# A change to a kernel

A Trainium2 kernel in Tile. Each change is traced through the code before it is run; then its result is given, and at the end why.

## The inputs

From the reference program:

~~~python
D_MODEL = 1024
BATCH = 1
SEQ = 256
DEPTH = 2
CTX_LEN = 256
GRID_W = 64
EPS = 1e-6
BR_WIDTH = D_MODEL // 2
N_BRANCH = 3
DA_SUB = 64
DA_VDIM = 2 * DA_SUB
DA_HEADS = BR_WIDTH // DA_VDIM
DA_QK = DA_HEADS * 2 * DA_SUB
BLOCK_Q = 128
ROPE_BASE = 10000.0
ROPE_NF = DA_SUB // 4
HY_WIDTH = BR_WIDTH
HY_SHORT = 3
HY_BANDS = 16
HY_EMB = 1 + 2 * HY_BANDS
HY_HIDDEN = 64
HY_TARGET = 1e-2
HY_FAST_DECAY = 0.3
HY_SLOW_DECAY = 1.5
HY_MIN_DECAY = math.log(HY_TARGET) / HY_SLOW_DECAY
HY_MAX_DECAY = math.log(HY_TARGET) / HY_FAST_DECAY
GM_WIDTH = BR_WIDTH
GM_GROUPS = 8
GM_CHUNK = 128
COL_K = 0
COL_V = COL_K + DA_QK
COL_Q = COL_V + BR_WIDTH
COL_GA = COL_Q + DA_QK
COL_HY = COL_GA + BR_WIDTH
COL_GB = COL_HY + 3 * HY_WIDTH
COL_GM = COL_GB + BR_WIDTH
COL_GC = COL_GM + 2 * GM_WIDTH
COL_MG = COL_GC + BR_WIDTH
COL_END = COL_MG + N_BRANCH * D_MODEL
DEPTH_2 = 1
HEAD_DIM = 64
ROPE_DIM = HEAD_DIM // 4
ROPE_THETA = 500000.0
NORM_EPS = 1e-6
ATTN_SCALE = HEAD_DIM ** -0.5
def setup_inputs(seed=0):
    out = dict(first_inputs(seed))
    for name, value in second_inputs(seed + 1).items():
        if name != "x":
            out[name + "_2"] = value
    return out
def setup_inputs(seed=0):
    import zlib
    import numpy as np
    out = dict(_drawn_inputs(seed))
    spreads = {}
    factors = {'ada_b': 2.77,
     'da_lambda': 6.628,
     'da_subln': 5.5,
     'hy_short_b': 3.892,
     'gm_ln_g': 8.0,
     'gm_ln_b': 8.0,
     'gm_bs': 3.044,
     'nsa_q_gain_2': 6.534,
     'nsa_kc_gain_2': 8.0,
     'nsa_ks_gain_2': 8.0,
     'nsa_kw_gain_2': 8.0,
     'nsa_pe_k_2': 8.0,
     'nsa_pe_v_2': 3.997,
     'moba_q_gain_2': 6.482,
     'moba_k_gain_2': 7.4,
     'g_ple_2': 3.849}
    for name, (base, spread) in spreads.items():
        noise = np.random.default_rng([zlib.crc32(name.encode()), seed]).standard_normal(out[name].shape)
        drawn = base * np.exp(spread * noise) if base else spread * noise
        out[name] = __import__('jax').numpy.asarray(drawn.astype(out[name].dtype))
    for name, factor in factors.items():
        out[name] = (out[name] * factor).astype(out[name].dtype)
    return out
~~~

## The kernel

This version passes the check below. Parts that the changes do not touch are left out, as marked.

~~~python
import math
from contextlib import ExitStack
import concourse.bass as bass
import concourse.tile as tile
from concourse import mybir
F32 = mybir.dt.float32
F32R = mybir.dt.float32r
I32 = mybir.dt.int32
AF = mybir.ActivationFunctionType
OP = mybir.AluOpType
AX = mybir.AxisListType
PSUM = bass.MemoryType.PSUM
EPS = 1e-6
NEG = -1.0e30
MAGIC = 12582912.0
INV2PI = 0.15915494309189535
C1 = 6.28125
C2 = 0.0019340515136718750
# ... lines 19 to 24 stand in the diff
        self.ctx, self.tc, self.nc, self.a, self.out = ctx, tc, tc.nc, a, out
        self._dbg = dbg
        self.n = 0
    def dbg(self, name, ap):
        if self._dbg is not None:
            self._dbg(name, ap)
    def nm(self, s):
        self.n += 1
        return f"{s}_{self.n}"
    def pool(self, name, bufs, psum=False, ctx=None):
        kw = dict(space=PSUM) if psum else {}
        return (ctx or self.ctx).enter_context(self.tc.tile_pool(name=name, bufs=bufs, **kw))
    def bank(self, w=512):
        return self.psm.tile([128, 512], F32, name=self.nm("pm"), tag="m")
    def gbank(self):
        return self.psg.tile([128, 512], F32, name=self.nm("pg"), tag="g")
    def tf(self, tag="tf"):
        return self.scr.tile([128, 512], F32, name=self.nm(tag), tag=tag, bufs=3 if tag == "tf" else 2)
    def col(self, n, tag="col"):
        return self.cols.tile([128, n], F32, name=self.nm(tag), tag=f"{tag}{n}")
    def mm(self, out, l, r, start=True, stop=True):
        self.nc.tensor.matmul(out, l, r, start=start, stop=stop)
# ... lines 47 to 49 left out
    def unit(self, ap, ku):
        nc = self.nc
        t = [p.tile([128, 1024], d, name=self.nm(n), tag=n)
             for p, d, n in ((self.wraw, F32, "raw"), (self.whi, F32R, "hi"), (self.wlo, F32R, "lo"))]
        n = ap.shape[-1]
        raw, hi, lo = [v[:, :n] for v in t]
        nc.sync.dma_start(raw, ap)
        nc.scalar.copy(hi, raw)
        nc.vector.tensor_tensor(lo, raw, hi.bitcast(F32), op=OP.subtract)
        return [v.rearrange("p (k c) -> p k c", k=ku) for v in (hi, lo)]
    def part_a(self, u, k0, f, op, T, o, first, last):
# ... lines 61 to 63 left out
        for k in range(ku):
            xh, xl = op(k0 + k)
            self.mm(o, hi[:, k, w], xh[:, :T], first and k == 0, False)
            self.mm(o, hi[:, k, w], xl[:, :T], False, False)
            self.mm(o, lo[:, k, w], xh[:, :T], False, last and k == ku - 1)
# ... lines 69 to 87 left out
    def part_b(self, u, k0, op, t, o, first, last, w=slice(0, 512)):
# ... lines 89 to 91 left out
        for k in range(ku):
            xh, xl = op(k0 + k)
            self.mm(o, xh[:, ts], hi[:, k, w], first and k == 0, False)
            self.mm(o, xh[:, ts], lo[:, k, w], False, False)
            self.mm(o, xl[:, ts], hi[:, k, w], False, last and k == ku - 1)
# ... lines 97 to 128 left out
    def hT_tile(self, xn, tcol, A, B, hTh, hTl):
        nc = self.nc
        for kh in range(2):
            ps = self.bank().rearrange("p (k t) -> p k t", k=4)
            for k in range(4):
                kk = kh * 4 + k
                nc.tensor.transpose(ps[:, k], xn[:, kk * 128:kk * 128 + 128], self.ident)
            tf = self.tf().rearrange("p (k t) -> p k t", k=4)
            if B is None:
                nc.vector.tensor_tensor(tf, ps, A[:, kh * 4:kh * 4 + 4].unsqueeze(2).to_broadcast([128, 4, 128]),
                                        op=OP.mult)
            else:
                for k in range(4):
                    kk = kh * 4 + k
                    nc.vector.tensor_scalar(tf[:, k], ps[:, k], A[:, kk:kk + 1], B[:, kk:kk + 1],
                                            op0=OP.mult, op1=OP.add)
            ks = slice(kh * 4, kh * 4 + 4)
            self.split(hTh[:, ks, tcol:tcol + 128], hTl[:, ks, tcol:tcol + 128], tf)
    def trans4(self, src, hi, lo):
        nc = self.nc
        ps = self.bank().rearrange("p (k t) -> p k t", k=4)
        for k in range(4):
            nc.tensor.transpose(ps[:, k], src[:, k * 128:k * 128 + 128], self.ident)
# ... lines 152 to 154 left out
            self.split(hi, lo, ps)
    def sin_red(self, out, a, n, shift=0.0, p=128):
        nc = self.nc
        k, r = self.tf()[:p, :n], self.tf()[:p, :n]
        if shift:
            nc.vector.tensor_scalar(r, a, shift, None, op0=OP.add)
            a = r
        nc.vector.tensor_scalar(k, a, INV2PI, MAGIC, op0=OP.mult, op1=OP.add)
        nc.vector.tensor_scalar(k, k, MAGIC, None, op0=OP.subtract)
        nc.vector.scalar_tensor_tensor(r, k, -C1, a, op0=OP.mult, op1=OP.add)
        nc.vector.scalar_tensor_tensor(r, k, -C2, r, op0=OP.mult, op1=OP.add)
        nc.vector.scalar_tensor_tensor(r, k, -C3, r, op0=OP.mult, op1=OP.add)
        nc.vector.tensor_scalar(r, r, PI_CLAMP, -PI_CLAMP, op0=OP.min, op1=OP.max)
        nc.scalar.activation(out, r, AF.Sin)
    def load_const(self, name, shape, dt=F32, pool=None, tag=None):
# ... lines 170 to 186 stand in the diff
        for q in range(4):
            self.mm(p2[:, q], rows[:, q * 128:q * 128 + 128], self.sel2)
        b = self.ada_b[:, l, ch * 4:ch * 4 + 4]
        nc.vector.tensor_tensor(self.mc[l][:, ch * 4:ch * 4 + 4, :], p2, b.unsqueeze(2).to_broadcast([128, 4, 2]),
                                op=OP.add)
    def mod_ab(self, l, kh):
        nc = self.nc
        ks = slice(kh * 4, kh * 4 + 4)
        for s in range(2):
            nc.vector.scalar_tensor_tensor(self.A[l][:, s, ks], self.mc[l][:, 8 + kh * 4:12 + kh * 4, s], 1.0,
                                           self.npre[:, l, ks], op0=OP.add, op1=OP.mult)
            nc.vector.tensor_copy(self.B[l][:, s, ks], self.mc[l][:, kh * 4:kh * 4 + 4, s])
    def gg_tile(self, l, s, g):
        nc = self.nc
        gc = self.col(8, "gcol")
        nc.vector.scalar_tensor_tensor(gc, self.mc[l][:, 16:24, s], 0.5, self.npost[:, l, :], op0=OP.mult, op1=OP.mult)
        for n in range(2):
            d = self.tf().rearrange("p (k t) -> p k t", k=4)
            nc.vector.tensor_tensor(d, self.ident.unsqueeze(1).to_broadcast([128, 4, 128]),
                                    gc[:, n * 4:n * 4 + 4].unsqueeze(2).to_broadcast([128, 4, 128]), op=OP.mult)
            ps = self.bank()
            self.mm(ps, self.ones, d.rearrange("p k t -> p (k t)"))
            nc.scalar.copy(g[:, n * 512:n * 512 + 512], ps)
    def filter_load(self, l):
        nc = self.nc
        f = self.filt
        s1, s2, s3, s4 = [self.slab(f"f{i}").rearrange("p a b -> p (a b)") for i in range(4)]
# ... lines 214 to 227 left out
        fc = f.tile([64, 4], F32, name=self.nm("ffc"), tag="ffc")
        nc.sync.dma_start(fc, self.a["hy_f_cols"][l])
        return w1, w2, w3, zT, hs, fc, eo, CS, dec, sqs
    def hyena_filter(self, l, ld):
# ... lines 232 to 235 left out
        for i, w in enumerate((w1, w2)):
            ps = self.bank()[:64, :256]
            self.mm(ps, w, src)
# ... lines 239 to 243 left out
        tcol = self.load_const("t0mask", [128, 2], pool=f)
        for t in range(2):
            h0 = self.bank()
            h1 = self.bank()
            self.mm(h0, src[:, t * 128:t * 128 + 128], w3[:, :512])
            self.mm(h1, src[:, t * 128:t * 128 + 128], w3[:, 512:])
# ... lines 250 to 257 left out
        for c in range(4):
            for t in range(2):
                self.mm(nps[:, 2 * c:2 * c + 2], sqs[:, t, c * 128:c * 128 + 128], self.ones[:, :2], t == 0, t == 1)
        ssq = self.col(4, "hss")
        nc.vector.tensor_copy(ssq, nps[:, :8].rearrange("p (c i) -> p c i", i=2)[:, :, 0])
        rr = f.tile([128, 4], F32, name=self.nm("rr"), tag="rr")
        self.rpow(rr, ssq)
        nc.vector.tensor_scalar(rr, rr, 1.0 / 256.0, None, op0=OP.mult)
        K = self.slab("hyK")
        for i in range(2):
            for fi in range(2):
                ps = self.bank()
                for t in range(2):
                    self.mm(ps, CS[:, t, i, fi * 128:fi * 128 + 128], eo[:, t, i], t == 0, t == 1)
                nc.scalar.copy(K[:, 2 * i + fi], ps)
        return K, rr
    def slab(self, name, dt=F32, T=None):
        return self.slabs.tile([128, 4, self.T], dt, name=self.nm(name), tag="slab")
    def short(self, ps, l, idx, o, nseg):
        nc = self.nc
        w = self.hsw[:, l]
        T = nseg * 256
        nc.scalar.activation(o, ps[:, :T], AF.Identity, bias=self.hsb[:, l, idx:idx + 1], scale=w[:, 1, idx:idx + 1])
        pv = ps[:, :T].rearrange("p (s t) -> p s t", s=nseg)
        ov = o.rearrange("p (s t) -> p s t", s=nseg)
        nc.vector.scalar_tensor_tensor(ov[:, :, 1:], pv[:, :, :255], w[:, 0, idx:idx + 1], ov[:, :, 1:],
                                       op0=OP.mult, op1=OP.add)
        nc.vector.scalar_tensor_tensor(ov[:, :, :255], pv[:, :, 1:], w[:, 2, idx:idx + 1], ov[:, :, :255],
                                       op0=OP.mult, op1=OP.add)
    def silu2(self, out, ps):
# ... lines 288 to 293 stand in the diff
        res = {}
        for name, idx in (("X1", 1), ("HV", 2), ("X0", 0)):
            bs = self.gemm_a(self.a["w_in"][l][W1CH[name]], op, T)
            s = self.slab("hy" + name)
            for b, f0, nf in bs:
                for i in range(nf):
                    f = f0 + i
                    self.short(b[:, i * T:i * T + T], l, idx * 4 + f, s[:, f, :T], nst)
# ... lines 302 to 310 stand in the diff
        nc = self.nc
        T = nst * 256
        C4 = self.C4
        PQ = []
        for s in range(nst):
            uT = self.slab("uT")
            for t in range(2):
                ps = self.bank().rearrange("p (k t) -> p k t", k=4)
                for f in range(4):
                    c0 = s * 256 + t * 128
                    nc.tensor.transpose(ps[:, f], u[:, f, c0:c0 + 128], self.ident)
                nc.scalar.copy(uT[:, t], ps.rearrange("p k t -> p (k t)"))
            pq = self.slab("pq")
            for fi in range(2):
                uc, uS = self.bank(), self.bank()
                for i, b in enumerate((uc, uS)):
                    for t in range(2):
                        self.mm(b, C4[:, t, i, fi * 128:fi * 128 + 128], uT[:, t], t == 0, t == 1)
# ... lines 329 to 339 left out
        for c in range(4):
            y = self.bank()
            for s in range(nst):
                for i in range(2):
                    for fi in range(2):
                        self.mm(y[:, s * 256:s * 256 + 256], PQ[s][:, 2 * i + fi, c * 128:c * 128 + 128],
                                C4[:, fi, i, :], i == 0 and fi == 0, i == 1 and fi == 1)
            t1 = self.tf()[:, :T]
            nc.scalar.activation(t1, y[:, :T], AF.Identity, bias=0.0, scale=rr[:, c:c + 1])
            nc.vector.scalar_tensor_tensor(t1, u[:, c, :T], self.hyb[:, l, c:c + 1], t1, op0=OP.mult, op1=OP.add)
            nc.vector.tensor_tensor(x0[:, c, :T], t1, x0[:, c, :T], op=OP.mult)
        return x0
    def rope1(self, out, ps, t):
# ... lines 353 to 355 left out
        cs = self.rope[:, t, 0].unsqueeze(1).to_broadcast([128, 8, 64])
        sn = self.rope[:, t, 1].rearrange("p (a h f) -> p a h f", a=2, h=2)
        tmp = self.tf()
        tv = tmp.rearrange("p (g a h f) -> p g a h f", g=8, a=2, h=2)
        nc.vector.tensor_tensor(out.rearrange("p (g d) -> p g d", g=8), ps.rearrange("p (g d) -> p g d", g=8), cs,
# ... lines 361 to 365 left out
    def qk_chunk(self, l, name, tiles, op, dst):
        nc = self.nc
        bs = self.gemm_b(self.a["w_in"][l][W1CH[name]], op, tiles)
        for t, b in zip(tiles, bs):
            r = self.tf()
            if t < 2:
                self.rope1(r, b, t)
# ... lines 373 to 375 left out
    def lam(self, l):
# ... lines 377 to 383 left out
        nc.vector.tensor_reduce(s, pr, axis=AX.X, op=OP.add)
        e = self.col(2, "lame")
        nc.scalar.activation(e, s, AF.Exp)
        li = 0.8 - 0.6 * math.exp(-0.3 * l)
        nl = self.c1.tile([128, 1], F32, name=self.nm("nlam"), tag=f"nlam{l}")
        nc.vector.tensor_tensor(nl, e[:, 1:2], e[:, 0:1], op=OP.subtract)
        nc.vector.tensor_scalar(nl, nl, li, None, op0=OP.subtract)
        sub = self.c1.tile([128, 1], F32, name=self.nm("sub"), tag=f"sub{l}")
# ... lines 392 to 394 left out
    def diff_tile(self, qt, kT, v, keys, qT, nl, yT):
# ... lines 396 to 401 left out
        for h in range(4):
# ... lines 403 to 405 left out
            p = self.att.tile([128, 2, 512], F32, name=self.nm("p"), tag="p")
            for m in range(2):
                r = slice(64 * m, 64 * m + 64)
                self.mm(sb[m][:, :KN], qT[r, h, qt * 128:qt * 128 + 128], kT[r, h, k0:k0 + KN])
                nc.vector.tensor_reduce(mx[:, m:m + 1], sb[m][:, :KN], axis=AX.X, op=OP.max)
# ... lines 411 to 423 left out
            for k in range(nk):
                nc.tensor.transpose(tp[:, k], w[:, k * 128:k * 128 + 128], self.ident)
            wT = self.att.tile([128, 4, 128], F32, name=self.nm("wT"), tag="wT")
            nc.scalar.copy(wT[:, :nk], tp[:, :nk])
            o = sb[1][:, :128]
            for k in range(nk):
                self.mm(o, wT[:, k], v[:, k0 // 128 + k, h * 128:h * 128 + 128], k == 0, k == nk - 1)
            jk = self.att.tile([128, 128], F32, name=self.nm("aj"), tag="aj")
# ... lines 432 to 440 left out
    def gmlp(self, l, tiles, op):
# ... lines 442 to 444 left out
        gsl = self.slab("gconst")
# ... lines 446 to 448 left out
            nc.sync.dma_start(lng[:, i], bass.AP(tensor=ap.tensor, offset=ap.offset + l * 512, ap=[[0, 128], [1, 512]]))
        wsT = gsl[:, 2:4].rearrange("p a (g q) -> p (a g) q", g=4)
        nc.sync.dma_start(wsT, self.a["gm_wsT"][l])
        v = self.slab("gv")
        bs = self.gemm_b(win[W1CH["GV"]], op, tiles)
        for t, b in zip(tiles, bs):
            sm = self.col(1, "gsm")
            vv = v[:, t]
            nc.scalar.activation(vv, b, AF.Gelu, accum_out=sm)
            mu = self.col(1, "gmu")
            nc.vector.tensor_scalar(mu, sm, -1.0 / 512.0, None, op0=OP.mult)
            nc.vector.tensor_scalar(vv, vv, mu, None, op0=OP.add)
            sv = self.col(1, "gsv")
            jk = self.tf()
            nc.scalar.activation(jk, vv, AF.Square, accum_out=sv)
            r = self.rstd_from(sv, 1.0 / 512.0)
            nc.vector.scalar_tensor_tensor(vv, vv, r, lng[:, 0], op0=OP.mult, op1=OP.mult)
            nc.vector.tensor_tensor(vv, vv, lng[:, 1], op=OP.add)
        u = self.slab("gu")
        bs = self.gemm_b(win[W1CH["GU"]], op, tiles)
        for t, b in zip(tiles, bs):
            nc.scalar.activation(u[:, t], b, AF.Gelu)
        for g in range(8):
            ps = self.bank()[:, :n * 64].rearrange("p (t d) -> p t d", t=n)
            gs = slice(g * 64, g * 64 + 64)
            self.mm(ps, wsT[:, g, :], v[:, :n, gs])
            nc.vector.scalar_tensor_tensor(u[:, :n, gs], ps, self.gbs[:, l, g:g + 1], u[:, :n, gs],
                                           op0=OP.add, op1=OP.mult)
        yT = self.slab("ycT")
        for t in tiles:
            self.trans4(u[:, t], yT[:, :, t * 128:t * 128 + 128], None)
        return yT
    def gate(self, ap, op, T, yT, sc):
        nc = self.nc
        gh, gl = self.slab("gh", F32R), self.slab("gl", F32R)
        for b, f0, nf in self.gemm_a(ap, op, T):
            fs = slice(f0, f0 + nf)
            g = self.tf("w")
            self.silu2(g, b)
# ... lines 488 to 491 left out
    def sel_chunk(self, ap, op, T):
        sel = self.slab("sel")
# ... lines 494 to 496 left out
    def up_chunk(self, ap, gop, T, sel, acc, outhl):
# ... lines 498 to 500 left out
        if first:
            acc = self.slab("acc")
# ... lines 503 to 506 left out
                                           op0=OP.add, op1=OP.mult)
            if first:
                continue
            nc.vector.tensor_tensor(acc[:, fs, :T], acc[:, fs, :T], t1, op=OP.add)
            if outhl is not None:
                self.split(outhl[0][:, fs, :T], outhl[1][:, fs, :T], acc[:, fs, :T])
        return acc
    def block1(self, x1):
        nc, a = self.nc, self.a
        self.mc = [self.c1.tile([128, 24, 2], F32, name=f"mc{l}") for l in range(2)]
        self.A = [self.c1.tile([128, 2, 8], F32, name=f"modA{l}") for l in range(2)]
        self.B = [self.c1.tile([128, 2, 8], F32, name=f"modB{l}") for l in range(2)]
        xin = [a["x"], a["ctx"]]
        xs = []
        for s in range(2):
# ... lines 522 to 529 stand in the diff
        nc.scalar.activation(th, c1, AF.Tanh, scale=0.5)
        nc.vector.tensor_scalar(th, th, 0.5, 0.5, op0=OP.mult, op1=OP.add)
        nc.vector.tensor_tensor(self.cs[:, :, 0:2], c1, th, op=OP.mult)
        for s in range(2):
            for t in range(2):
                r = self.row_rstd(xs[s][:, t])
                nc.vector.tensor_scalar(xs[s][:, t], xs[s][:, t], r, None, op0=OP.mult)
# ... lines 537 to 542 stand in the diff
            self.mod_ab(0, kh)
            for k in range(kh * 4, kh * 4 + 4):
                ps = self.gbank() if kh == 0 else self.bank()
                for s in range(2):
                    for t in range(2):
                        c0 = s * 256 + t * 128
                        nc.tensor.transpose(ps[:, c0:c0 + 128], xs[s][:, t, k * 128:k * 128 + 128], self.ident)
                tf = self.tf()
                for s in range(2):
                    sl = slice(s * 256, s * 256 + 256)
                    if s == 0:
                        nc.vector.tensor_scalar(tf[:, sl], ps[:, sl], self.A[0][:, s, k:k + 1],
                                                self.B[0][:, s, k:k + 1], op0=OP.mult, op1=OP.add)
                    else:
                        nc.scalar.activation(tf[:, sl], ps[:, sl], AF.Identity, bias=self.B[0][:, s, k:k + 1],
                                             scale=self.A[0][:, s, k:k + 1])
                self.split(hTh[:, k], hTl[:, k], tf)
        filt = self.hyena_filter(0, fl)
        def wide(s):
            return s.rearrange("p a b -> p (a b)").rearrange("p (t d) -> p t d", t=2)
        for l in range(2):
            nst = 2 if l == 0 else 1
            tiles = [0, 1, 2, 3][:2 * nst]
            T = 256 * nst
            def op(k, hTh=hTh, hTl=hTl):
                return hTh[:, k], hTl[:, k]
            win = a["w_in"][l]
            if l == 0:
                K, rr = filt
                bg = [lambda p=p: self.mod_chunk(*p) for p in
                      ((0, 4), (0, 5), (1, 0), (1, 2), (1, 1), (1, 3), (1, 4), (1, 5))]
            u, x0 = self.hyena_in(l, nst, op, bg if l == 0 else [])
            if l == 1:
                K, rr = self.hyena_filter(l, self.filter_load(l))
            yb = self.hyena_core(l, nst, u, x0, K, rr)
            nl, sub = self.lam(l)
            yc = self.gmlp(l, tiles, op)
            kT, v = self.slab("kT"), self.slab("v")
            self.qk_chunk(l, "K", [0, 1, 2, 3], op, kT)
            for t, b in enumerate(self.gemm_b(win[W1CH["V"]], op, [0, 1, 2, 3])):
                nc.scalar.copy(v[:, t], b)
            qT = self.slab("qT")
            self.qk_chunk(l, "Q", tiles, op, qT)
            ya = self.slab("yaT")
            for t in tiles:
                self.diff_tile(t, kT, v, (0, 512) if t < 2 else (256, 256), qT, nl, ya)
            accs = [None, None]
            outs = []
            for bi, (gn, yT, sc) in ((1, ("GB", yb, 0.5)), (2, ("GC", yc, 0.5)), (0, ("GA", ya, sub))):
                gop = self.gate(win[W1CH[gn]], op, T, yT, sc)
                for n in range(2):
                    sel = self.sel_chunk(win[W1CH["MG"] + bi * 2 + n], op, T)
                    hl = None
                    if bi == 0:
                        hl = (self.slab("oh", F32R), self.slab("ol", F32R))
                        outs.append(hl)
                    accs[n] = self.up_chunk(a["w_branch"][l, bi, n], gop, T, sel, accs[n], hl)
            if l == 0:
                for kh in range(2):
                    self.mod_ab(1, kh)
            def oop(k, outs=outs):
                h = outs[k // 4]
                return h[0][:, k % 4], h[1][:, k % 4]
            ggs = self.slab("gg").rearrange("p a b -> p (a b)").rearrange("p (s n) -> p s n", s=2)
            for s in range(nst):
                self.gg_tile(l, s, ggs[:, s])
            raw0 = self.slab("raw0")
            ss = self.col(8, "oss")
            bs = self.gemm_b(a["w_out"][l, 0], oop, tiles)
            for t, b in zip(tiles, bs):
                nc.scalar.copy(raw0[:, t], b)
                jk = self.tf()
                nc.scalar.activation(jk, b, AF.Square, scale=1.0 / 64.0, accum_out=ss[:, 2 * t:2 * t + 1])
            bs = self.gemm_b(a["w_out"][l, 1], oop, tiles, "t")
            if l == 0:
                hTh = self.hT.tile([128, 8, 512], F32R, name="hTh1", tag="hTh")
                hTl = self.hT.tile([128, 8, 512], F32R, name="hTl1", tag="hTl")
                xr = [wide(self.slab("xr")) for _ in range(2)]
                for s in range(2):
                    nc.sync.dma_start(xr[s], xin[s].rearrange("(t p) d -> p t d", p=128))
                xw = wide(self.slab("xw"))
# ... lines 624 to 647 left out
    def rope_tables(self):
        nc = self.nc
        pos = self.load_const("pos", [128, 3], I32, pool=self.c2)
        invf = self.load_const("invf", [128, 8], pool=self.c2)
# ... lines 652 to 660 left out
        for dst, shift in ((self.c16, math.pi / 2), (self.s16, 0.0)):
# ... lines 662 to 665 left out
    def norm_rope(self, dst, src, gain, tc, H, P=128):
# ... lines 667 to 671 left out
        nc.vector.tensor_reduce(ss, sq.rearrange("p (h d) -> p h d", h=H), axis=AX.X, op=OP.add)
# ... lines 673 to 688 left out
        tm = self.scr.tile([128, 2, 8, 16], F32, name=self.nm("rt"), tag="rt")[:P, :, :H]
# ... lines 690 to 696 left out
    def soft_unit(self, t, mms, vs):
# ... lines 698 to 700 left out
        for dst, l, r in mms:
            self.mm(s[:, dst, :KN], l, r)
# ... lines 703 to 705 left out
        nc.vector.tensor_reduce(mx, s[:, :, :KN], axis=AX.X, op=OP.max)
        nb = self.col(2, "nb")
        nc.vector.tensor_scalar(nb, mx, -0.125, None, op0=OP.mult)
        p = self.att.tile([128, 2, 256], F32, name=self.nm("p"), tag="p")
# ... lines 710 to 713 left out
        for m in range(2):
            for k in range(t + 1):
                nc.tensor.transpose(tp[:, m, k], p[:, m, k * 128:k * 128 + 128], self.ident)
        wT = self.att.tile([128, 2, 2, 128], F32, name=self.nm("wT"), tag="wT")
# ... lines 718 to 721 left out
        for m in range(2):
            for k in range(t + 1):
                self.mm(o[:, m], wT[:, m, k], vs(m, k), k == 0, k == t)
        return o, rs
    def compress(self, ck, vbig):
        nc, a = self.nc, self.a
        X = self.slab("cX").rearrange("p a b -> p (a b)").rearrange("p (v g t) -> p v g t", v=2, g=2)
# ... lines 729 to 731 left out
        pe = self.load_const("pe", [128, 2, 16], pool=self.c2)
        FP = self.slab("cF").rearrange("p a b -> p (a b)").rearrange("p (v j r) -> p v j r", v=2, j=16)
# ... lines 734 to 739 left out
        sel32 = self.load_const("sel32", [128, 32], pool=self.c2)
        gm = self.load_const("gmask", [32, 2], pool=self.c2)
        vm = self.load_const("vmask", [128, 8], pool=self.c2)
        w2 = self.load_const("c_w2", [128, 2, 2, 64], pool=self.c2)
        res = []
        for v in range(2):
            hp = self.bank()[:, :256]
            for jq in range(4):
                w1 = self.slab("cw1")
                nc.sync.dma_start(w1, a["c_w1"][v, jq // 2][:, (jq % 2) * 4:(jq % 2) * 4 + 4])
                for jj in range(4):
                    j = jq * 4 + jj
                    q = 32 * (j % 4)
                    self.mm(hp[q:q + 32], FP[:, v, j, :], w1[:, jj, :], j < 4, j >= 12)
# ... lines 754 to 756 left out
            for i in range(2):
                self.mm(hT[:, i * 32:i * 32 + 32], rows[:, i * 128:i * 128 + 128], sel32)
            ha = self.scr.tile([128, 64], F32, name=self.nm("ha"), tag="ha", bufs=1)
            self.silu2(ha, hT)
            h4 = self.scr.tile([128, 2, 4, 32], F32, name=self.nm("h4"), tag="h4", bufs=1)
# ... lines 762 to 764 left out
            for i in range(2):
                self.mm(o, h4[:, i].rearrange("p b r -> p (b r)"), w2[:, v, i], i == 0, i == 1)
            res.append(o)
            if v == 0:
# ... lines 769 to 774 left out
                nc.tensor.transpose(tp, kb.rearrange("p g d -> p (g d)"), self.ident[:32, :32])
# ... lines 776 to 781 left out
    def cmp_tile(self, t, qT, gate, oc):
        nc = self.nc
        ps = self.bank()[:, :128]
        for i in range(4):
            self.mm(ps[:, i * 32:i * 32 + 32], qT[:, i, t * 128:t * 128 + 128], self.kcT)
        sh = [128, 8, 16]
        p = self.scr.tile([128, 8, 16], F32, name=self.nm("cp"), tag="cp", bufs=1)
# ... lines 789 to 791 left out
        nc.vector.tensor_reduce(mx, p, axis=AX.X, op=OP.max)
# ... lines 793 to 796 left out
        nc.vector.tensor_reduce(s, p, axis=AX.X, op=OP.add)
# ... lines 798 to 802 left out
        nc.tensor.transpose(tp, p.rearrange("p h c -> p (h c)"), self.ident)
        pT = self.scr.tile([128, 128], F32, name=self.nm("cpT"), tag="cpT", bufs=1)
        nc.scalar.copy(pT, tp)
        self.mm(oc, pT, self.vbig.rearrange("p h d -> p (h d)"))
        return cf
    def block2(self, x):
# ... lines 809 to 814 left out
        self.causal = self.load_const("causal", [128, 128], pool=self.c2)
        self.cmask = self.load_const("cmpmask", [128, 2, 2, 16], pool=self.c2)
        g2 = self.load_const("g_cols", [128, 3, 8], pool=self.c2)
        def new_hT(i):
            hh = self.hT.tile([128, 8, 256], F32R, name=self.nm("h2h"), tag="hTh")
            hl = self.hT.tile([128, 8, 256], F32R, name=self.nm("h2l"), tag="hTl")
            def tile_(t):
                r = self.row_rstd(x[:, t])
                xw = self.slab("xw2").rearrange("p a b -> p (a b)")
# ... lines 824 to 831 left out
        qT = self.slab("q2T")
# ... lines 833 to 840 left out
        for t in range(2):
# ... lines 842 to 846 left out
            for s in range(2):
                nc.tensor.transpose(tp[:, s], kn[:, s * 128:s * 128 + 128], self.ident)
# ... lines 849 to 867 left out
        ynh, ynl = self.slab("ynh", F32R), self.slab("ynl", F32R)
# ... lines 869 to 892 left out
        for nmx, gi in (("MQ", 4), ("MK", 5)):
            bs = self.gemm_b(w[W2CH[nmx]], op, [0, 1])
            d = self.slab("mT")
# ... lines 896 to 901 left out
        vm = self.slab("vm").rearrange("p (t a) b -> p t (a b)", t=2)
        for t in range(2):
            nc.scalar.copy(vm[:, t], bs[t])
        ymh, yml = self.slab("ymh", F32R), self.slab("yml", F32R)
# ... lines 906 to 921 left out
        for bi, (gh, gl) in enumerate(((ynh, ynl), (ymh, yml))):
            for n in range(2):
                hl = None
                if bi:
                    hl = (self.slab("o2h", F32R), self.slab("o2l", F32R))
# ... lines 927 to 942 left out
        phl = self.slab("pT", F32R)
# ... lines 944 to 946 left out
        ple = [self.slab("ple").rearrange("p a b -> p (a b)") for _ in range(2)]
# ... lines 948 to 956 left out
        for j in range(NJ):
# ... lines 958 to 961 left out
            ah = self.att.tile([128, 2, 256], F32R, name=self.nm("ah"), tag="p")
            al = self.att.tile([128, 2, 256], F32R, name=self.nm("al"), tag="wT")
# ... lines 964 to 984 left out
                nc.vector.scalar_tensor_tensor(o, th, 1.0, ple[t][:, ns], op0=OP.add, op1=OP.mult)
                nc.vector.tensor_tensor(o, o, x[:, t, ns], op=OP.add)
                nc.sync.dma_start(self.out.rearrange("(t p) d -> t p d", p=128)[t][:, ns], o)
    def phase_pools(self, es, tag, T, hT, raw, hi, lo, slabs, g, m):
        def P(n, bufs, psum=False):
            return self.pool(tag + n, bufs, psum, es)
        self.scr = P("scr", 2)
        self.att = P("att", 2)
        self.cols = P("cols", 3)
        self.hT = P("hT", hT)
        self.wraw, self.whi, self.wlo = P("wraw", raw), P("whi", hi), P("wlo", lo)
        self.slabs = P("slabs", slabs)
        self.T = T
        self.psg, self.psm = P("psg", g, True), P("psm", m, True)
# ... lines 999 to 1005 stand in the diff
        nc.vector.memset(self.mhalf, -0.5)
        x1 = self.const.tile([128, 2, 1024], F32, name="x1")
        with ExitStack() as es:
# ... lines 1009 to 1024 stand in the diff
            self.phase_pools(es, "b", 256, 1, 4, 7, 7, 15, 4, 4)
            self.block2(x1)
def prepare(inp):
    import numpy as np
    f32 = np.float32
    def c(v):
        return np.ascontiguousarray(v)
    def chunks(w, cols=512):
        K, N = w.shape[-2:]
        v = w.reshape(w.shape[:-2] + (K // 256, 2, 128, N // cols, cols))
        n = v.ndim
        lead = tuple(range(n - 5))
        v = v.transpose(lead + (n - 2, n - 5, n - 3, n - 4, n - 1))
        return c(v.reshape(v.shape[:-2] + (2 * cols,)))
    def chunks_a(w):
        K, N = w.shape[-2:]
        v = w.reshape(w.shape[:-2] + (K // 512, 4, 128, N // 512, 2, 256))
        n = v.ndim
        lead = tuple(range(n - 6))
        v = v.transpose(lead + (n - 3, n - 2, n - 6, n - 4, n - 5, n - 1))
        return c(v.reshape(lead and v.shape[:len(lead)] + (N // 512, K // 256, 128, 1024) or (N // 512, K // 256, 128, 1024)))
    def mixed(w, is_a):
        b, a_ = chunks(w), chunks_a(w)
        return c(np.where(np.array(is_a)[:, None, None, None], a_, b))
    def cols(v, n):
        return v.reshape(v.shape[:-1] + (n, 128))
    g = {k: np.asarray(v) for k, v in inp.items()}
# ... lines 1052 to 1069 stand in the diff
    o["hy_f_cols"] = c(np.stack([g["hy_f_b1"], g["hy_f_b2"], g["hy_f_freq"][:, 0], g["hy_f_freq"][:, 1]], axis=-1))
# ... lines 1071 to 1077 stand in the diff
    qp = np.array([(i + 4 * q) * 64 + d for i in range(4) for q in range(2) for d in range(64)])
    gp = np.array([1280 + (i + 4 * q) * 3 + j for j in range(3) for i in range(4) for q in range(2)])
    r = np.arange
    order = np.concatenate([qp, r(768, 1280), r(1304, 4888)])
    o["w_in_2"] = mixed(wi[:, order], [ch >= 5 for ch in range(9)])
    o["w_in_2c"] = chunks(wi[:, np.concatenate([r(512, 768), gp])], 280)[0]
    o["w_up_2"] = c(np.stack([chunks_a(g["w_up_nsa_2"][0][qp]), chunks_a(g["w_up_moba_2"][0])]))
    o["w_out_2"] = chunks(g["w_out_2"][0])
    fi = g["w_ffn_in_2"][0]
    fo = np.concatenate([np.concatenate([r(j * 256, j * 256 + 256), 2816 + r(j * 256, j * 256 + 256)]) for j in range(11)])
    o["w_ffn_in_2"] = chunks_a(fi[:, fo])
    o["w_ffn_out_2"] = c(g["w_ffn_out_2"][0].reshape(11, 2, 128, 1024))
    o["w_ple_gate_2"] = chunks(g["w_ple_gate_2"][0])
    o["w_ple_proj_2"] = c(g["w_ple_proj_2"][0].reshape(2, 128, 1024))
    o["pT"] = c(g["p_2"][0, 0].T.reshape(2, 128, 256).transpose(1, 0, 2))
    for n in ("nsa_q_gain_2", "nsa_kc_gain_2", "nsa_ks_gain_2", "nsa_kw_gain_2", "moba_q_gain_2", "moba_k_gain_2"):
        o[n] = c(g[n])
    o["g_cols"] = c(np.stack([g["g_mix_2"][0], g["g_ffn_2"][0], g["g_ple_2"][0]]).reshape(3, 8, 128).transpose(2, 0, 1))
    pos = g["positions_2"][0]
    pos = pos.astype(np.int32) if pos.dtype != np.int32 else pos
    pc = np.concatenate([pos[31::16][:15], pos[:1]])
    o["pos"] = c(np.stack([pos[:128], pos[128:], np.tile(pc, 8)], axis=1))
    def pe2(v):
        return v.reshape(2, 16, 64).transpose(0, 2, 1).reshape(128, 16)
    o["pe"] = c(np.stack([pe2(g["nsa_pe_k_2"][0]), pe2(g["nsa_pe_v_2"][0])], axis=1))
    def cw1(v):
        return v.reshape(2, 16, 64, 256).transpose(1, 0, 2, 3).reshape(2, 8, 128, 256).transpose(0, 2, 1, 3)
# ... lines 1105 to 1112 stand in the diff
    o["vmask"] = c(((rr[:, None] // 32 == np.arange(8)[None] // 2) & ((rr[:, None] % 32) // 16 == np.arange(8)[None] % 2))
                   .astype(f32))
    o["causal"] = np.where(rr[None] <= rr[:, None], 0.0, NEG).astype(f32)
    cend = np.arange(16) * 16 + 31
    cend[15] = 1 << 20
    ok = cend[None] <= np.arange(256)[:, None]
    cm = np.stack([np.where(ok, 0.0, NEG), ok.astype(np.float64)], axis=1).astype(f32)
    o["cmpmask"] = c(cm.reshape(2, 128, 2, 16).transpose(1, 0, 2, 3))
    o["invf"] = c(np.broadcast_to((f32(500000.0) ** (-np.arange(8, dtype=f32) / f32(8))).astype(f32), (128, 8)))
    tt = np.arange(256)
    th = 2 * np.pi * (tt[None] + 0.5) / 512.0
    def dft(shift):
# ... lines 1125 to 1131 stand in the diff
    colp = np.tile(np.arange(64, dtype=f32), 4)
# ... lines 1133 to 1139 stand in the diff
    z = np.concatenate([t, np.cos(bands * wpos), -np.sin(bands * wpos)], axis=-1).astype(f32)
    o["zT"] = c(z.T)
    deltas = np.abs(np.linspace(math.log(1e-2) / 1.5, math.log(1e-2) / 0.3, 512, dtype=f32))
    o["decay"] = c(np.exp(-t * deltas).astype(f32).reshape(2, 128, 512).transpose(1, 0, 2))
# ... lines 1144 to 1149 stand in the diff
    import concourse.bacc as bacc
    from concourse.bass_utils import run_bass_kernel_spmd
    arrays = prepare(inputs)
    nc = bacc.Bacc("TRN2", target_bir_lowering=False, num_devices=1)
    aps = {n: nc.dram_tensor(n, v.shape, mybir.dt.from_np(v.dtype), kind="ExternalInput").ap() for n, v in arrays.items()}
    out = nc.dram_tensor("out_0_dram", (256, 1024), F32, kind="ExternalOutput").ap()
    with tile.TileContext(nc) as tc, ExitStack() as ctx:
        Body(ctx, tc, aps, out).run()
    r = run_bass_kernel_spmd(nc, [arrays], core_ids=[0])
    return np.asarray(r.results[0]["out_0_dram"]).reshape(1, 256, 1024)
~~~

## The check

Each version is built for the chip and then run in the instruction-level simulator with its race detector on. The run must end, and the outputs must be finite and agree with the reference within bounds. A version can fail by a data race, a semaphore race, a deadlock, NaN or inf, wrong values, a read of memory that it has not written, or a refusal by the build. The simulator fills memory that was never written with NaN and refuses most reads of bytes that still belong to an earlier tile. Tile gives a tile its slot at its first write; tiles of one tag take their slots in the order in which the code first writes them, while other ready work may be reordered; a deadlock over slots is found when the kernel is built. The race detector takes semaphore waits and drains, with what follows from them, as order. Queue order serves between TensorE's matmuls and transposes, except in the row-tile case below; on another engine it does not order a compute instruction's write after an earlier compute instruction's read, whatever the distance. It also counts as data races, when nothing orders them, two engines on one PSUM bank and 32-partition quadrant, reads included; two matmuls from different row tiles of one tiling mode into one bank and quadrant; and two Pool instructions in which different Q7 cores both read or both write the same 16 partitions, the cores being counted from each operand's start partition. A wait on an engine's compute instruction covers its earlier compute instructions. Most reads of SBUF or PSUM bytes last written under another tensor's name are refused, padding included.

## Change 1, to the kernel above

~~~diff
--- before.py
+++ after.py
@@ -19,6 +19,8 @@
 C3 = 1.2556659146019e-06
 PI_CLAMP = 3.1415925
 W1CH = dict(K=0, V=1, Q=2, GA=3, X0=4, X1=5, HV=6, GB=7, GU=8, GV=9, GC=10, MG=11)
+PACK_A = dict(ident=(128,), cin=(8, 2), sel2=(2,), ada_b=(2, 24), npre=(2, 8), npost=(2, 8))
+PACK_B = dict(C4=(2, 2, 256), rope=(2, 2, 64), hsw=(2, 3, 12), hsb=(2, 12), hyb=(2, 4), gbs=(2, 8))
 W2CH = dict(Q=0, KV=1, MQ=2, MK=3, MV=4, GA=5, GB=7)
 class Body:
     def __init__(self, ctx, tc, a, out, dbg=None):
@@ -170,17 +172,28 @@
         t = (pool or self.const).tile(shape, dt, name=self.nm(name), tag=tag or name)
         self.nc.sync.dma_start(t, self.a[name])
         return t
+    def load_pack(self, name, spec, pool):
+        n = sum(math.prod(v) for v in spec.values())
+        t = pool.tile([128, n], F32, name=self.nm(name), tag=name)
+        self.nc.sync.dma_start(t, self.a[name])
+        o = 0
+        for k, v in spec.items():
+            w = math.prod(v)
+            p = t[:, o:o + w]
+            if len(v) == 2:
+                p = p.rearrange("p (a b) -> p a b", a=v[0])
+            elif len(v) == 3:
+                p = p.rearrange("p (a b c) -> p a b c", a=v[0], b=v[1])
+            setattr(self, k, p)
+            o += w
     def mod_chunk(self, l, ch):
         nc = self.nc
         ps = self.bank()
-        for u in range(4):
-            raw = self.wraw.tile([128, 1024], F32, name=self.nm("raw"), tag="raw")
+        for u in range(2):
+            raw = self.slab("ada")
             nc.sync.dma_start(raw, self.a["ada_w"][l, ch, u])
-            raw = raw.rearrange("p (k c) -> p k c", k=2)
-            for j in range(2):
-                k = 2 * u + j
-                q = 32 * (k % 4)
-                self.mm(ps[q:q + 32, :], self.cs[:, k, :], raw[:, j, :], start=(k < 4), stop=(k >= 4))
+            for j in range(4):
+                self.mm(ps[32 * j:32 * j + 32, :], self.cs[:, 4 * u + j, :], raw[:, j, :], start=(u == 0), stop=(u == 1))
         rows = self.tf("th")
         nc.vector.tensor_copy(rows, ps)
         p2 = self.bank()[:, :8].rearrange("p (k s) -> p k s", k=4)
@@ -288,6 +301,9 @@
         t = self.tf("th")[:, :ps.shape[-1]]
         self.nc.scalar.activation(t, ps, AF.Tanh, scale=0.5)
         self.nc.vector.scalar_tensor_tensor(out, t, 1.0, ps, op0=OP.add, op1=OP.mult)
+    def step(self, bg):
+        if bg:
+            bg.pop(0)()
     def hyena_in(self, l, nst, op, bg):
         nc = self.nc
         T = nst * 256
@@ -302,9 +318,7 @@
                 if name == "HV":
                     fs = slice(f0, f0 + nf)
                     nc.vector.tensor_tensor(s[:, fs, :T], s[:, fs, :T], res["X1"][:, fs, :T], op=OP.mult)
-            for b in bg[:3]:
-                b()
-            del bg[:3]
+            self.step(bg)
             res[name] = s
         return res["HV"], res["X0"]
     def hyena_core(self, l, nst, u, x0, K, rr):
@@ -522,8 +536,9 @@
             t = self.slab("xs").rearrange("p a b -> p (a b)").rearrange("p (t d) -> p t d", t=2)
             nc.sync.dma_start(t, xin[s].rearrange("(t p) d -> p t d", p=128))
             xs.append(t)
-        c1 = self.c1.tile([128, 8, 2], F32, name="cin")
-        nc.sync.dma_start(c1, a["cc"])
+            if s == 0:
+                self.load_pack("packA", PACK_A, self.const)
+        c1 = self.cin
         self.cs = self.c1.tile([128, 8, 32], F32, name="cs")
         nc.vector.memset(self.cs, 0.0)
         th = self.col(16, "cth").rearrange("p (k s) -> p k s", k=8)
@@ -537,6 +552,7 @@
         hTh = self.hT.tile([128, 8, 512], F32R, name="hTh0", tag="hTh")
         hTl = self.hT.tile([128, 8, 512], F32R, name="hTl0", tag="hTl")
         fl = self.filter_load(0)
+        self.load_pack("packB", PACK_B, self.c1)
         for kh in range(2):
             self.mod_chunk(0, kh)
             self.mod_chunk(0, 2 + kh)
@@ -999,7 +1015,6 @@
     def run(self):
         nc, a = self.nc, self.a
         self.const = self.pool("const", 1)
-        self.ident = self.load_const("ident", [128, 128])
         self.ones = self.const.tile([128, 128], F32, name="ones")
         nc.vector.memset(self.ones, 1.0)
         self.mhalf = self.const.tile([128, 1], F32, name="mhalf")
@@ -1009,16 +1024,6 @@
             self.c1 = self.pool("c1", 1, ctx=es)
             self.filt = self.pool("filt", 1, ctx=es)
             self.phase_pools(es, "a", 512, 1, 3, 4, 4, 10, 4, 4)
-            self.sel2 = self.load_const("sel2", [128, 2], pool=self.c1)
-            self.ada_b = self.load_const("ada_b", [128, 2, 24], pool=self.c1)
-            self.npre = self.load_const("npre", [128, 2, 8], pool=self.c1)
-            self.npost = self.load_const("npost", [128, 2, 8], pool=self.c1)
-            self.hsw = self.load_const("hsw", [128, 2, 3, 12], pool=self.c1)
-            self.hsb = self.load_const("hsb", [128, 2, 12], pool=self.c1)
-            self.hyb = self.load_const("hyb", [128, 2, 4], pool=self.c1)
-            self.gbs = self.load_const("gbs", [128, 2, 8], pool=self.c1)
-            self.C4 = self.load_const("dft_u", [128, 2, 2, 256], pool=self.c1)
-            self.rope = self.load_const("rope1", [128, 2, 2, 64], pool=self.c1)
             self.block1(x1)
         with ExitStack() as es:
             self.c2 = self.pool("c2", 1, ctx=es)
@@ -1052,18 +1057,18 @@
     o = {}
     o["x"] = c(g["x"][0])
     o["ctx"] = c(g["ctx"][0])
-    o["cc"] = c(np.stack([g["c"][0], g["c_ctx"]]).reshape(2, 8, 128).transpose(2, 1, 0))
-    o["ada_w"] = chunks(g["ada_w"])
-    o["ada_b"] = c(cols(g["ada_b"], 24).transpose(2, 0, 1))
-    o["npre"] = c(cols(g["norm_pre"], 8).transpose(2, 0, 1))
-    o["npost"] = c(cols(g["norm_post"], 8).transpose(2, 0, 1))
+    cin = c(np.stack([g["c"][0], g["c_ctx"]]).reshape(2, 8, 128).transpose(2, 1, 0))
+    o["ada_w"] = c(g["ada_w"].reshape(2, 2, 4, 128, 6, 512).transpose(0, 4, 1, 3, 2, 5))
+    ada_b = c(cols(g["ada_b"], 24).transpose(2, 0, 1))
+    npre = c(cols(g["norm_pre"], 8).transpose(2, 0, 1))
+    npost = c(cols(g["norm_post"], 8).transpose(2, 0, 1))
     ia = [ch not in (0, 1, 2, 8, 9) for ch in range(17)]
     o["w_in"] = c(np.stack([chunks(g["w_in"][0]), mixed(g["w_in"][1], ia)]))
     o["da_lambda"] = c(g["da_lambda"])
     o["da_subln"] = c(g["da_subln"])
-    o["hsw"] = c(cols(g["hy_short_w"], 12).transpose(3, 0, 1, 2))
-    o["hsb"] = c(cols(g["hy_short_b"], 12).transpose(2, 0, 1))
-    o["hyb"] = c(cols(g["hy_bias"], 4).transpose(2, 0, 1))
+    hsw = c(cols(g["hy_short_w"], 12).transpose(3, 0, 1, 2))
+    hsb = c(cols(g["hy_short_b"], 12).transpose(2, 0, 1))
+    hyb = c(cols(g["hy_bias"], 4).transpose(2, 0, 1))
     o["hy_f_w1"] = c(g["hy_f_w1"])
     o["hy_f_w2"] = c(g["hy_f_w2"])
     o["hy_f_w3"] = c(g["hy_f_w3"])
@@ -1071,7 +1076,7 @@
     o["gm_ln_g"] = c(g["gm_ln_g"])
     o["gm_ln_b"] = c(g["gm_ln_b"])
     o["gm_wsT"] = c(g["gm_ws"].transpose(0, 3, 1, 2))
-    o["gbs"] = c(g["gm_bs"].transpose(2, 0, 1))
+    gbs = c(g["gm_bs"].transpose(2, 0, 1))
     o["w_branch"] = c(np.stack([chunks(g["w_branch"][0]), chunks_a(g["w_branch"][1])]))
     o["w_out"] = chunks(g["w_out"])
     wi = g["w_in_2"][0]
@@ -1105,8 +1110,8 @@
     o["c_w1"] = c(np.stack([cw1(g["nsa_ck_w1_2"][0]), cw1(g["nsa_cv_w1_2"][0])]))
     o["c_w2"] = c(np.stack([g["nsa_ck_w2_2"][0].reshape(2, 128, 64), g["nsa_cv_w2_2"][0].reshape(2, 128, 64)])
                   .transpose(2, 0, 1, 3))
-    o["ident"] = np.eye(128, dtype=f32)
-    o["sel2"] = c((np.arange(128)[:, None] % 32 == np.arange(2)[None]).astype(f32))
+    ident = np.eye(128, dtype=f32)
+    sel2 = c((np.arange(128)[:, None] % 32 == np.arange(2)[None]).astype(f32))
     o["sel32"] = c((np.arange(128)[:, None] % 32 == np.arange(32)[None]).astype(f32))
     rr = np.arange(128)
     o["gmask"] = c(((rr[:32, None] // 16) == np.arange(2)[None]).astype(f32))
@@ -1125,7 +1130,7 @@
         ang = (tt[:, None] + shift) * th
         v = np.stack([np.cos(ang), np.sin(ang)], axis=1).astype(f32)
         return c(v.reshape(2, 128, 2, 256).transpose(1, 0, 2, 3))
-    o["dft_u"] = dft(0.5)
+    C4 = dft(0.5)
     o["dft_k"] = dft(0.0)
     inv = (f32(10000.0) ** (-np.arange(16, dtype=f32) / f32(16))).astype(f32)
     row = np.repeat(np.arange(4, dtype=f32), 64)
@@ -1133,7 +1138,7 @@
     ang = np.stack([row[:, None] * inv, colp[:, None] * inv], axis=1)
     cs, sn = np.cos(ang), np.sin(ang)
     tab = np.stack([np.stack([cs, cs], axis=2).reshape(256, 64), np.stack([-sn, sn], axis=2).reshape(256, 64)], axis=1)
-    o["rope1"] = c(tab.astype(f32).reshape(2, 128, 2, 64).transpose(1, 0, 2, 3))
+    rope = c(tab.astype(f32).reshape(2, 128, 2, 64).transpose(1, 0, 2, 3))
     t = np.linspace(0.0, 1.0, 256, dtype=f32)[:, None]
     wpos = (f32(2.0 * math.pi / 256) * np.arange(256, dtype=f32))[:, None]
     bands = np.linspace(1e-4, 15, 16, dtype=f32)[None]
@@ -1144,6 +1149,10 @@
     m = np.ones((128, 2), f32)
     m[0, 0] = 0.0
     o["t0mask"] = m
+    loc = locals()
+    for n, spec in (("packA", PACK_A), ("packB", PACK_B)):
+        o[n] = c(np.concatenate([loc[k].reshape(128, -1) for k in spec], axis=1))
+        assert o[n].dtype == f32 and all(loc[k].size == 128 * math.prod(v) for k, v in spec.items())
     return o
 def kernel(**inputs):
     import numpy as np
~~~

### Trace

1. Hunks in diff order.
 - Constants: adds `PACK_A` (128+16+2+48+16+16 = 226 floats) and `PACK_B` (1024+256+72+24+8+16 = 1400 floats).
 - `load_pack`: one tile and one DMA per pack, with views bound to `self.ident`, `self.cin`, `self.sel2` and so on.
 - `mod_chunk`: two trips of a `self.slab("ada")` tile [128,4,512] in place of four `raw` tiles [128,1024]; PSUM bank tag `m`, four 32-partition quadrants.
 - `step(bg)`: pops one entry and calls it.
 - `hyena_in`: `self.step(bg)` replaces running and deleting `bg[:3]`.
 - `block1`: packA is loaded after the first `xs` DMA, `c1 = self.cin`, and packB is loaded after `filter_load(0)`.
 - `run`: eleven `load_const` calls removed.
 - `prepare`: arrays become locals, `ada_w` gets a new layout, and the packs are concatenated at the end.

2. Pack layout: does each view match its array? `cin` is reshape(2,8,128).transpose(2,1,0), giving (128,8,2), which is spec (8,2). `hsw` is (128,2,3,12), spec (2,3,12). `hsb` is (128,2,12), `hyb` (128,2,4), `gbs` (128,2,8), `C4` (128,2,2,256), `rope` (128,2,2,64), `ident` (128,128), `sel2` (128,2). The concatenation iterates `for k in spec`, the same order as `load_pack`'s offset walk. The assert on `loc[k].size` holds for each. `loc = locals()` is taken in the body of `prepare`, where all these names are bound. The layouts agree.

3. Moved first reads: who writes `ident`, `cin` and `sel2` before use? The packA DMA is issued in the `s == 0` trip, before `c1 = self.cin`, before `mod_chunk(0, 0)` reads `sel2`, and before the transposes read `ident`. packB comes before the `kh` loop. `hsw`, `hsb` and `C4` are read in `hyena_in` and `hyena_core`, `rope` in `rope1`, `gbs` in `gmlp`, all later. Whether the omitted lines of `filter_load` read a packB member is not printed; the printed ones do not. Tile tracks the slices of the pack tile, so the DMA is waited on.

4. Phase b reads `self.ident` after the `c1` pool has closed. packA is in `self.const`, which stays open, so those bytes remain its own. No printed phase b line reads a packB view.

5. `mod_chunk` data. `ada_w` is reshaped to (2,2,4,128,6,512) and transposed by (0,4,1,3,2,5), giving [l, ch, u, p, j, c]. The slab in phase a is [128,4,512] with T = 512, equal to the source [128,4,512]. Row u*512 + j*128 + p is block k = 4u+j, and the stationary operand is `self.cs[:, 4 * u + j, :]`. They match.

6. Accumulation flags. For u=0, j=0..3 each start a group in their own quadrant of the bank. For u=1, j=0..3 add with `start` false. The Trainium skill's PSUM page says that a first matmul clears the written bits for its bank and the quadrants it writes, so quadrant j=1's clear leaves quadrant 0's sum alone. All use K=128, so the row tile is one and only the column tile differs. The bank is read by `tensor_copy(rows, ps)` after all of them, under Tile's dependency. This is sound.

7. Slab slots: could ten slots deadlock? At the first `mod_chunk`, `xs` holds 2 and `f0..f3` hold at most 4, leaving at least 4. Each chunk takes 2, read only by its own matmuls, which depend on `cs` and the PSUM banks. The `cs` computation depends on packA alone. So `ada` slots return without waiting on a later slab. `hyK` is written after the f slabs are loaded and needs one slot. In `hyena_in` K, X1, HV and X0 are at most 4 live, plus 2. No cycle appears.

8. Space: the pack sums equal the old separate constants, and const grows by 98 floats (392 bytes) in phase b. Growth is small.

9. `hyena_in`'s background work: are all eight entries still run? The list for l=0 is (0,4), (0,5), (1,0), (1,2), (1,1), (1,3), (1,4), (1,5). The old loop over three names ran 3, 3 and 2, which is all eight. The new `self.step(bg)` is indented at the level of the name loop, outside the loop over `bs`. Run by hand: name X1 pops (0,4); name HV pops (0,5); name X0 pops (1,0). `hyena_in` then returns with five entries left.

10. Does any other place drain the rest? `step` is new in this diff, so no omitted, unchanged line calls it, and its one added call is the one above. In `block1`, `bg` is passed only as `bg if l == 0 else []`. The lines from that call down to `mod_ab(1, kh)` are all printed, and none pops `bg` or calls `mod_chunk`. `hyena_core`, `gmlp`, `gate` and `up_chunk` do not receive `bg`. So chunks (1,2), (1,1), (1,3), (1,4) and (1,5) never execute.

11. What is written of `self.mc[1]`? `mod_chunk(1, 0)` writes `self.mc[l][:, ch * 4:ch * 4 + 4, :]`, columns 0..3. Columns 4..23 of the [128,24,2] tile have no writer. `mc1` is its own tile in `c1`, with no memset.

12. First reader: at the end of l=0, `mod_ab(1, 0)` evaluates `self.mc[l][:, 8 + kh * 4:12 + kh * 4, s]`, columns 8..11, unwritten. The next trip reads 12..15 and also `kh * 4:kh * 4 + 4` = 4..7, unwritten too. `gg_tile(0, ...)` reads `mc[0]` 16..23, written by (0,4) and (0,5), so layer 0 is complete. The read in `mod_ab(1, 0)` meets bytes filled with NaN and never written; from there A[1] would carry NaN into the next layer.

13. Weighing: the packs, the `ada_w` layout, the matmul flags and the slab slots close. The lost five chunks are certain on every schedule. The build has no visible objection, because the tile does have one writer. The first failure is forecast at `mod_ab(1, 0)` as a read of memory never written; NaN in the output is its consequence and the second possible label.

Verdict before the run: it reads memory that it has not written, or goes out of bounds (chance of passing: 3 in 100).

### Result

The version read memory that it had not written, or went out of bounds.

~~~text
RuntimeError: Attempt to read data for sbuf tensor mc1_100 (id: 10) accessed memory that's uninitialized
~~~

## Trying a fix

Steps 9 to 12 found this fault: `mc1_100` in the message is `mc1`, whose columns 4 to 23 lack writers because five `bg` entries never run. A repair must run them before `mod_ab(1, kh)`; five single `self.step(bg)` calls in layer 0 keep the one-at-a-time intent.

~~~diff
--- before.py
+++ after.py
@@ -592,12 +592,17 @@
                 K, rr = self.hyena_filter(l, self.filter_load(l))
             yb = self.hyena_core(l, nst, u, x0, K, rr)
+            self.step(bg)
             nl, sub = self.lam(l)
             yc = self.gmlp(l, tiles, op)
+            self.step(bg)
             kT, v = self.slab("kT"), self.slab("v")
             self.qk_chunk(l, "K", [0, 1, 2, 3], op, kT)
+            self.step(bg)
             for t, b in enumerate(self.gemm_b(win[W1CH["V"]], op, [0, 1, 2, 3])):
                 nc.scalar.copy(v[:, t], b)
+            self.step(bg)
             qT = self.slab("qT")
             self.qk_chunk(l, "Q", tiles, op, qT)
+            self.step(bg)
             ya = self.slab("yaT")
             for t in tiles:
~~~

Three pops in `hyena_in` and five here run all eight entries before `mod_ab(1, kh)`; in layer 1 the list is empty. The new risk is slab slots: after the Q chunk `yb`, `yc`, `kT`, `v` and `qT` hold five of ten, and a chunk adds at most two `ada` tiles, which only its own matmuls read. Wrong values later, hidden until now, remain possible but look unlikely. Chance of passing: 90 in 100.

The patched version passed the check.

The run confirms that the eight calls supply what layer 1 reads; the patched version was not run on a chip. The patch cures the fault: the five chunks now execute, and no check is touched. It gives up no part of the change, though five chunks are now issued after `hyena_in` returns, where the original issued all eight in the three trips of its loop. The try asked more than the code needs when it put all five before `mod_ab(1, kh)`: that call needs (1,2), (1,1) and (1,3), while (1,4) and (1,5) write columns 16 to 23, whose first printed reader is `gg_tile` in layer 1. Its count of five slabs takes it that the left-out lines of the helpers hold no further slab. By the code, emptying `bg` right after `hyena_in` would also mend it; that was not run. No run tested any added call alone.

## Why change 1 failed

The rule is that most reads of SBUF or PSUM need an earlier write to the same bytes under the same tile's name; it comes from the check and the message. Before the change, `for b in bg[:3]` with `del bg[:3]` emptied the list inside `hyena_in`, long before `mod_ab(1, kh)`.

The fault is not the simulator's alone: by the code, 20 of the 24 modulation columns of layer 1 are never computed, so it would use whatever SBUF held. That was not run.

The trace in hindsight. Step 9 decided it: three calls against eight entries leave five. Step 10 ruled out another drain, and steps 11 and 12 reached the tensor and read that fit the message; these deciding steps hold.

Recounted: the packs are 226 and 1400 floats, and const grows by 98 floats or 392 bytes. The run names the tensor but not the column, so the first read at columns 8 to 11 rests on the code.

Step 3 left open whether unprinted lines of `filter_load` read a packB member. The patched version keeps the packs, the `ada_w` layout, the flags and the `ada` slabs, and its pass supports steps 2 to 8 on the simulator only.

To carry over. When the way a deferred-work list is drained changes, count the entries that are run against the entries listed, and check that every entry runs before the first read of what it writes.
